# A change to a kernel

A Trainium2 kernel in raw Bass. Each change is traced through the code before it is run; then its result is given, and at the end why.

## The inputs

From the reference program:

~~~python
D_MODEL = 1024
BATCH = 1
SEQ = 256
DEPTH = 1
D_MIX = D_MODEL
GLA_HEADS = 4
GLA_DV = (D_MIX // 2) // GLA_HEADS
GLA_DK = GLA_DV // 2
GLA_LOWRANK = 16
GLA_TAU = 16.0
GLA_CHUNK = 16
ATT_HEADS = 8
ATT_HD = (D_MIX - GLA_HEADS * GLA_DV) // ATT_HEADS
DILATIONS = ((128, 1), (512, 4), (2048, 16))
ATT_BLOCK = 128
N_GROUPS = 4
EXPERTS_PER_GROUP = 8
N_EXPERTS = N_GROUPS * EXPERTS_PER_GROUP
TOP_K = 2
D_FF_EXPERT = 512
MOE_BLOCK = 128
EPS = 1e-6
GLA_QK = GLA_HEADS * GLA_DK
GLA_V = GLA_HEADS * GLA_DV
ATT_W = ATT_HEADS * ATT_HD
IN_SIZES = (GLA_QK, GLA_QK, GLA_V, GLA_V, GLA_LOWRANK, ATT_W, ATT_W, ATT_W)
IN_SPLITS = tuple(sum(IN_SIZES[:i + 1]) for i in range(len(IN_SIZES) - 1))
IN_COLS = sum(IN_SIZES)
CTX_LEN = 256
GRID_W = 64
CHUNK = 64
HG_DK = 128
HG_HEADS = D_MODEL // HG_DK
HG_DV = D_MODEL // HG_HEADS
HG_FDIM = HG_HEADS * HG_DK
HG_VDIM = HG_HEADS * HG_DV
ML_HEADS = 4
ML_DV = D_MODEL // ML_HEADS
ML_DK = ML_DV // 2
ML_QKDIM = ML_HEADS * ML_DK
def setup_inputs(seed=0):
    out = dict(first_inputs(seed))
    for name, value in second_inputs(seed + 1).items():
        if name != "x":
            out[name + "_2"] = value
    return out
def setup_inputs(seed=0):
    import zlib
    import numpy as np
    out = dict(_drawn_inputs(seed))
    spreads = {}
    factors = {'router_group_b': 6.566,
     'router_expert_b': 3.429,
     'ctx_2': 2.771,
     'b_ada_2': 2.693,
     'norm1_g_2': 8.0,
     'norm2_g_2': 11.787,
     'hg_lb_logits_2': 6.852,
     'hg_norm_g_2': 8.0,
     'ml_conv_b_2': 64.0,
     'ml_norm_g_2': 44.694,
     'b_group_2': 20.003,
     'b_router_2': 46.504,
     'final_norm_g_2': 7.995,
     'ml_conv_w_2': 6.702}
    for name, (base, spread) in spreads.items():
        noise = np.random.default_rng([zlib.crc32(name.encode()), seed]).standard_normal(out[name].shape)
        drawn = base * np.exp(spread * noise) if base else spread * noise
        out[name] = jnp.asarray(drawn.astype(out[name].dtype))
    for name, factor in factors.items():
        out[name] = (out[name] * factor).astype(out[name].dtype)
    return out
~~~

## The kernel

This version passes the check below. Parts that the changes do not touch are left out, as marked.

~~~python
from contextlib import ExitStack, contextmanager
import concourse.bass as bass
from concourse import mybir
ALU = mybir.AluOpType
ACT = mybir.ActivationFunctionType
AX_X = mybir.AxisListType.X
F32 = mybir.dt.float32
I32 = mybir.dt.int32
U8 = mybir.dt.uint8
P = 128
D = 1024
T = 256
TT = T // P
KD = D // P
# ... lines 15 to 23 left out
NE, NG, EPG = 32, 4, 8
FF = 512
KF = FF // P
SLOTS = 32
MAXBLK = 2 * T // SLOTS + NE
class Chain:
    def __init__(self, sem):
        self.sem, self.n = sem, 0
# ... lines 32 to 38 left out
def phase(nc, tag):
    sems = []
    with ExitStack() as st:
        def sb(name, shape, dt=F32):
            return st.enter_context(nc.sbuf_tensor(tag + name, shape, dt))
        def sem(name):
            sems.append(nc.alloc_semaphore(tag + name))
            return sems[-1]
        yield st, sb, sem
    nc.clear_and_free_semaphores(sems)
    nc.all_engine_barrier()
def setup(nc, stack):
# ... lines 51 to 54 left out
    c.ring = sb("weight_ring", [P, 6, KD * FF])
    c.h = sb("residual", [P, TT, D])
    c.ident = sb("ident", [P, P])
    c.ones = sb("ones", [P, P])
    c.neg_half = sb("neg_half", [P, 16])
# ... lines 60 to 70 left out
    c.ps = stack.enter_context(nc.psum_tensor("ps", [P, 8, BANK], F32))
    c.vch = Chain(stack.enter_context(nc.semaphore("vector_steps")))
# ... lines 73 to 102 left out
def piece(c, slot, n=FF, k=KD):
    return c.ring[:, slot, 0:k * n].rearrange("p (k n) -> p k n", k=k)
def load_one(c, sp, sems, u, which, W, e=None, third=None):
    e = bass.ds(u, 1) if e is None else e
    slot = 3 * u + which
    if which == 2:
        src = W[2][0, e].rearrange("o (p k) f -> p o (k f)", k=KF)
    else:
        src = W[which][0, e].rearrange("o (p k) f -> p o (k f)", k=KD)
    dst = c.ring[:, slot, :] if u < 2 else third[:, which, :]
    sp.dma_start(dst.rearrange("p (o n) -> p o n", o=1), src).then_inc(sems[slot], 16)
def load_cols(c, sp, sems, slot, w, a):
    sp.dma_start(piece(c, slot), w[0, :, a:a + 512].rearrange("(k p) n -> p k n", p=P)).then_inc(sems[slot], 16)
def row_view(ap, a, b, parts=P):
    return ap[0:1, a:b].to_broadcast([parts, b - a])
PT_GROUPS = [(it, jt, half) for it in range(TT) for jt in range(it + 1) for half in range(2)]
def mixer1(c, t, mod):
    nc, ps, h = c.nc, c.ps, c.h
    with phase(nc, "m1_") as (st, sb, sem):
# ... lines 122 to 128 left out
        stat = sb("stat", [P, 2, 16])
# ... lines 130 to 148 left out
        add = sb("add", [P, TT, T])
# ... lines 150 to 173 left out
        s_sq, s_stat, s_rstd, s_n = sem("squares"), sem("stat"), sem("rstd"), sem("normed")
# ... lines 175 to 209 left out
        def _(sp):
# ... lines 211 to 223 left out
            W = [t[x] for x in ("expert_w1", "expert_w3", "expert_w2")]
            for x in read_order[NX - 6:]:
                sp.wait_ge(*read(x))
                load_one(c, sp, c.s_e1, slots[x] // 3, slots[x] % 3, W)
        @block.gpsimd
        def _(pool):
            link = lambda ins: c.pch(pool, ins)
            pool.memset(c.neg_half[:], -0.5).then_inc(s_zero, 1)
# ... lines 232 to 238 left out
            pool.memset(c.ones[:], 1.0).then_inc(s_iota, 1)
            pool.wait_ge(s_stat, 1)
            pool.wait_ge(s_zero, 1)
            pool.tensor_tensor(stat[:, 1, 0:TT], stat[:, 0, 0:TT], c.neg_half[:, 0:TT], ALU.pow).then_inc(s_rstd, 1)
# ... lines 243 to 245 left out
            pool.dma_start(gn[:], row_view(t["gla_norm_g"], 0, GDV)).then_inc(s_gn, 16)
# ... lines 247 to 251 left out
            pool.tensor_tensor(stat[:, 1, 0:8], stat[:, 0, 0:8], c.neg_half[:, 0:8], ALU.pow).then_inc(s_orstd, 1)
        @block.tensor
        def _(pe):
# ... lines 255 to 287 left out
            def scores(it, heads, bank):
                w = (it + 1) * P
                for a in heads:
                    r = slice((a % 2) * 64, (a % 2) * 64 + 64)
# ... lines 292 to 295 left out
            def p_transposes(g):
                it, jt, half = PT_GROUPS[g]
# ... lines 298 to 302 left out
                for q in range(4):
                    last = pe.transpose(ps[:, g % 4, q * P:(q + 1) * P], src[:, half * 4 + q, jt * P:(jt + 1) * P], c.ident[:])
# ... lines 305 to 319 left out
            def level(l):
# ... lines 321 to 327 left out
                for hh in range(2):
                    for tile in range(TT if l < NLV else 1):
                        for par in range(2):
                            r = slice(par * 64, par * 64 + 64)
# ... lines 332 to 341 left out
            def mod_total(i):
                pe.wait_ge(s_mptk, i + 1)
                for q in range(4):
                    last = pe.matmul(ps[:, 6, (4 * i + q) * 2:(4 * i + q) * 2 + 2], mpart[:, i % 2, q * P:(q + 1) * P], pick[:],
                                     start=False, stop=(i == NP_ - 1 and q == 3), skip_group_check=True)
                last.then_inc(s_msum, 1)
            def mod_piece(i):
                pe.wait_ge(*has_come(ADA + i))
                if i == 0:
# ... lines 351 to 353 left out
                    pe.matmul(ps[:, 6, 0:2 * NC], brow[:], each[:].rearrange("p k r -> p (k r)"), start=True, stop=False, skip_group_check=True)
# ... lines 355 to 414 left out
            def merge(tt, half, ks):
                for k in ks:
                    last = pe.matmul(ps[:, 4 + 2 * half + tt, :], nT[:, k, tt * P:(tt + 1) * P], piece(c, slots[WO + half])[:, k, :],
                                     start=(k == 4), stop=(k == 3))
                return last
            for half in range(2):
                pe.wait_ge(*has_come(WO + half))
# ... lines 422 to 433 left out
            for tt in range(TT):
                pe.wait_ge(s_cT, tt + 1)
                for half in range(2):
                    merge(tt, half, range(4)).then_inc(s_mix, 1)
        @block.scalar
        def _(act):
# ... lines 440 to 446 left out
            act.activation(junk, h[:, 1, :], ACT.Square, accum_out=stat[:, 0, 1:2]).then_inc(s_sq, 1)
            act.wait_ge(s_rstd, 1)
            act.activation(n[:, 1, :], h[:, 1, :], ACT.Copy, scale=stat[:, 1, 1:2]).then_inc(s_n, 1)
# ... lines 450 to 503 left out
            for g, (it, jt, half) in enumerate(PT_GROUPS):
                act.wait_ge(s_PT, g + 1)
                hs = slice(half * 4, half * 4 + 4)
# ... lines 507 to 546 left out
        def _(dve):
# ... lines 548 to 550 left out
            dve.tensor_tensor_reduce(sq[:], h[:, 0, :], h[:, 0, :], 1.0, 0.0, ALU.mult, ALU.add, stat[:, 0, 0:1]).then_inc(s_sq, 1)
            dve.wait_ge(s_sq, 2)
            dve.tensor_scalar(stat[:, 0, 0:TT], stat[:, 0, 0:TT], 1.0 / D, EPS, ALU.mult, ALU.add).then_inc(s_stat, 1)
            dve.wait_ge(s_rstd, 1)
            dve.tensor_scalar(n[:, 0, :], h[:, 0, :], stat[:, 1, 0:1], None, ALU.mult).then_inc(s_n, 1)
# ... lines 556 to 591 left out
            def take_s1(half):
                dve.wait_ge(s_S, half + 2)
                for par in range(2):
                    a = 4 * half + par
                    ins = dve.tensor_tensor(S1[:, a:a + 3:2, :], ps[:, (2, 0)[half] + par, :].rearrange("p (q n) -> p q n", q=2),
# ... lines 597 to 622 left out
            for i in range(2):
                link(dve.tensor_tensor_scan(G[:, i, :], c.ones[:, 0:1].to_broadcast([P, T]), zT[:, i, :],
# ... lines 625 to 658 left out
            for i2 in range(TT):
# ... lines 660 to 662 left out
                link(dve.tensor_reduce(stat[:, 0, i2 * 4:i2 * 4 + 4], sq[:, 0:512].rearrange("p (a n) -> p a n", a=4), AX_X, ALU.add))
            dve.tensor_scalar(stat[:, 0, 0:8], stat[:, 0, 0:8], 1.0 / GDV, EPS, ALU.mult, ALU.add).then_inc(s_ostat, 1)
            dve.wait_ge(s_orstd, 1)
            dve.wait_ge(s_gn, 16)
            for i2 in range(TT):
                o = n[:, i2, 0:512].rearrange("p (a n) -> p a n", a=4)
                link(dve.tensor_tensor(o, o, stat[:, 1, i2 * 4:i2 * 4 + 4][:, :, None].to_broadcast([P, 4, P]), ALU.mult))
                link(dve.tensor_tensor(o, o, gn[:, None, :].to_broadcast([P, 4, P]), ALU.mult))
                dve.tensor_tensor(n[:, i2, 0:512], n[:, i2, 0:512], gr[:, i2, :], ALU.mult).then_inc(s_cat, 1)
            for tt in range(TT):
                for half in range(2):
                    dve.wait_ge(s_mix, 2 * tt + half + 1)
                    link(dve.tensor_tensor(h[:, tt, half * 512:half * 512 + 512], h[:, tt, half * 512:half * 512 + 512],
                                           ps[:, 4 + 2 * half + tt, :], ALU.add))
O_HQ, O_HF, O_HV, O_HG = 0, 1024, 3072, 4096
O_MQ, O_MV, O_MI, O_MG, O_P11, O_P12 = 5120, 6144, 7168, 7184, 8208, 9232
def context(c, t, sb, sem, nT, sq, wide):
    ps = c.ps
# ... lines 681 to 706 left out
    half = sb("ctx_w", [P, 2, KD * 256])
# ... lines 708 to 724 left out
    stat = sb("ctx_stat", [P, 2, TT])
# ... lines 726 to 735 left out
    s_sq, s_rs, s_gm, s_xn = sem("ctx_squares"), sem("ctx_rstd"), sem("ctx_gain"), sem("ctx_normed")
# ... lines 737 to 741 left out
    def sp_group(sp, g):
        a = cols[g]
        sp.dma_start(half[:, g % 2, :].rearrange("p (k n) -> p k n", k=KD),
# ... lines 745 to 760 left out
    def pool_start(pool):
        pool.wait_ge(c.s_small, SMALL)
        pool.tensor_scalar(mcol[:, 1, :], c.modc[:, 1, KD:2 * KD], 1.0, None, ALU.add).then_inc(s_gm, 1)
        pool.wait_ge(s_gm, 1)
        pool.tensor_tensor(mcol[:, 0, :], c.gain2[:, 0, :], mcol[:, 1, :], ALU.mult).then_inc(s_gm, 1)
        pool.wait_ge(s_sq, 2)
        pool.tensor_scalar(stat[:, 0, :], stat[:, 0, :], 1.0 / D, EPS, ALU.mult, ALU.add).then_inc(s_rs, 1)
        pool.wait_ge(s_rs, 1)
        pool.tensor_tensor(stat[:, 1, :], stat[:, 0, :], c.neg_half[:, 0:TT], ALU.pow).then_inc(s_rs, 1)
    def act_squares(act):
        act.wait_ge(s_x, 16)
        for tt in range(TT):
            act.activation(wideF, xc[:, tt, :], ACT.Square, accum_out=stat[:, 0, tt:tt + 1]).then_inc(s_sq, 1)
            if tt == 0:
                act.wait_ge(s_sq, 1)
    def act_scale(act):
        act.wait_ge(s_rs, 2)
        for tt in range(TT):
            act.activation(xc[:, tt, :], xc[:, tt, :], ACT.Copy, scale=stat[:, 1, tt:tt + 1]).then_inc(s_xn, 1)
# ... lines 780 to 786 left out
    def act_rows(act):
        act.wait_ge(s_gm, 2)
# ... lines 789 to 858 left out
    def pe_main(pe, i):
# ... lines 860 to 863 left out
        w = half[:, g % 2, :].rearrange("p (k n) -> p k n", k=KD)
# ... lines 865 to 867 left out
        for j in range(2):
# ... lines 869 to 874 left out
            if kind in ("mv", "hv"):
                mm = pe.matmul(o, c.ones[0:1, :], brow[:, g % 2, :], start=False, stop=True)
# ... lines 877 to 931 left out
        link = lambda ins: c.vch(dve, ins)
        link(dve.memset(Vm[:, :, MDV:VW], 1.0))
        dve.memset(Xc, 0.0).then_inc(s_pad, 1)
    def dve_step(dve, i):
        link = lambda ins: c.vch(dve, ins)
# ... lines 937 to 946 left out
        if i == 2:
            dve.wait_ge(s_ln, 1)
            link(dve.tensor_tensor(LF, LF, az, ALU.subtract))
            one = c.ones[0:MH, 0:1].to_broadcast([MH, T])
# ... lines 951 to 982 left out
        if i in at_step and groups[at_step[i]][0] in ("mk", "hf"):
# ... lines 984 to 997 left out
            else:
# ... lines 999 to 1002 left out
                for j in range(2):
# ... lines 1004 to 1006 left out
                    link(dve.tensor_tensor_scan(fs, fs, c.ones[:, 0:1].to_broadcast([P, T]), 1.0, ALU.mult, ALU.mult))
# ... lines 1008 to 1016 left out
def moe(c, t, w, last):
    nc, ps, h = c.nc, c.ps, c.h
    with phase(nc, w["tag"]) as (st, sb, sem):
        NR = NG + NE
        STATIC = NE - 2
        SETS = w["sets"]
        TURNS = STATIC // SETS
        mod = w.get("mod")
        gain, shift = c.egain, c.eshift
        if mod is not None:
# ... lines 1027 to 1031 left out
        stat = sb("stat", [P, 2, 4])
# ... lines 1033 to 1035 left out
        rb = sb("rb", [P, NR])
        gl = sb("group_logits", [P, TT, NG])
        el = sb("expert_logits", [P, TT, NE])
        tri = sb("tri", [P, P])
# ... lines 1040 to 1045 left out
        ghot = sb("ghot", [P, TT, NG])
        gtmp = sb("gtmp", [P, TT, NG])
# ... lines 1048 to 1050 left out
        both = sb("both", [P, TT, NE])
# ... lines 1052 to 1057 left out
        nblk = sb("nblk", [P, NE])
        nblk_i = sb("nblk_i", [P, NE], I32)
        cum = sb("cum", [P, NE])
        base = sb("base", [P, NE])
        cmp = sb("cmp", [1, MAXBLK - NE, NE])
        eid = sb("eid", [1, MAXBLK - NE])
        eid_i = sb("eid_i", [1, MAXBLK], I32)
        npair = sb("npair", [1, 1])
        npair_i = sb("npair_i", [1, 1], I32)
        wide = sb("wide", [P, 8, P])
        srow = sb("srow", [P, 2, T])
        wrow = sb("wrow", [P, 2, T])
        sp_ = sb("slot_of_partition", [P, 1])
        Gt = sb("Gt", [P, TT, SLOTS])
        Gtmp = sb("Gtmp", [P, TT, SLOTS])
        GwT = sb("GwT", [P, T])
        Gw2 = sb("Gw2", [P, T])
        xg = sb("xg", [P, KD, SLOTS])
        xT = sb("xT", [P, KD, SLOTS])
        act_g = sb("act_g", [P, P])
        g = sb("g", [P, KF, 32])
        gT = sb("gT", [P, KF, 32])
# ... lines 1080 to 1086 stand in the diff
        s_hot, s_pos, s_slot, s_rows, s_rtk = (sem(x) for x in ("hot", "pos_done", "slots", "rows_done", "rows_taken"))
        parts = sq[:, 0:T]
        s_table, s_pad, s_part, s_ptk = sem("block_table"), sem("router_padded"), sem("logit_parts"), sem("parts_taken")
        sems = w["sems"]
        s_w1, s_w3, s_w2 = (sems[x::3] for x in range(3))
        s_half = [sem(f"second_half_in{j}") for j in range(4)]
        third = sb("third_set", [P, 3, KD * FF]) if SETS == 3 else None
        s_up, s_gather, s_comb, s_xm, s_down = (sem(x) for x in (
            "up_done", "gather_done", "combine_done", "x_scaled", "down_done"))
        s_silu, s_xg, s_y = sem("silu_done"), sem("x_transposed"), sem("y_taken")
        s_g, s_gT, s_Gt, s_xT, s_Gw = (sem(x) for x in ("g_ready", "gT_ready", "Gt_ready", "xT_ready", "Gw_ready"))
        s_vo = sem("vector_order")
        s_sum, s_end = sem("end_squares"), sem("end_rows")
        s_out = sem("out_done")
        VO = 5 if x is None else 6
        W = [t[w[x]] for x in ("w1", "w3", "w2")]
        acc = lambda tt, a, b: ps[:, a:b, tt * 256:(tt + 1) * 256]
        def count(eng):
            eng.wait_ge(s_table, 1)
            return eng.value_load(npair_i[0:1, 0:1], min_val=1, max_val=(MAXBLK - STATIC) // 2)
        block = st.enter_context(nc.Block())
        @block.sync
# ... lines 1109 to 1126 stand in the diff
                    sp.dma_start(gate_m[32 * m:32 * m + 32, :], row_view(mod, at, at + 256, 32)).then_inc(s_gm, 16)
            for which in w["late"]:
                load_one(c, sp, sems, 1, which, W)
# ... lines 1130 to 1137 stand in the diff
                sp.wait_ge(s_up, done)
                for half in range(2):
                    cs = slice(half * KD * FF // 2, (half + 1) * KD * FF // 2)
                    for which in range(2):
                        sp.dma_start(c.ring[:, 3 * u + which, cs].rearrange("p (o n) -> p o n", o=1),
                                     W[which][0, e].rearrange("o (p k) f -> p o (k f)", k=KD)[:, :, cs]).then_inc((sems[3 * u + which], s_half[2 * u + which])[half], 16)
                sp.wait_ge(s_down, done)
                load_one(c, sp, sems, u, 2, W, e)
            pairs = count(sp)
            er = sp.alloc_register(w["tag"] + "expert")
            def expert_of(i):
                sp.load(er, eid_i[0:1, bass.ds(i, 1)])
                return bass.ds(sp.snap(er), 1)
            with sp.Fori(0, pairs) as q:
                for u in range(2):
                    load_last(u, expert_of(2 * q + (STATIC + u)), 2 * q + (STATIC + u - 1))
            if last:
                o = t["out"].rearrange("b (t p) d -> p (b t) d", p=P)
                for tt in range(TT):
                    sp.wait_ge(s_end, tt + 1)
                    sp.dma_start(o[:, tt, :], n[:, tt, :]).then_inc(s_out, 16)
                sp.wait_ge(s_out, 16 * TT)
            else:
                sp.wait_ge(s_up, 2 * pairs + STATIC)
                for p in (0, 1, 3):
                    m2_load(c, sp, t, p)
                sp.wait_ge(s_down, 2 * pairs + STATIC)
                m2_load(c, sp, t, 2)
        @block.gpsimd
        def _(pool):
# ... lines 1168 to 1181 stand in the diff
            pool.tensor_tensor(stat[:, 1, 0:TT], stat[:, 0, 0:TT], c.neg_half[:, 0:TT], ALU.pow).then_inc(s_rstd, 1)
        @block.tensor
        def _(pe):
            pe.wait_ge(s_n, 2)
            for b in range(4):
                for q in range(4):
# ... lines 1188 to 1194 stand in the diff
                    pe.wait_ge((s_nTa, s_nTd)[(k // 2) % 2], k // 4 + 1)
                j = k % 2
                mm = pe.matmul(ps[RW * j:RW * j + RW, 4, 0:T], rw[:, k, :], nT[:, k, :], start=(k < 2), stop=(k >= KD - 2))
            mm.then_inc(s_part, 1)
            pe.wait_ge(s_g, 1)
            for tt in range(TT):
                mm = pe.matmul(ps[:, 5, tt * RW:(tt + 1) * RW], parts[:, tt * P:(tt + 1) * P], halves, start=True, stop=True)
            mm.then_inc(s_lg, 1)
            def residual():
                for m in range(4):
                    mm = pe.matmul(ps[:, m, :].rearrange("p (t n) -> p t n", t=TT), c.ident[:], h[:, :, m * 256:(m + 1) * 256],
                              start=True, stop=False, skip_group_check=True)
                mm.then_inc(s_comb, 1)
            if x is not None:
# ... lines 1209 to 1219 stand in the diff
                        mm = pe.matmul(ps[32 * j:32 * j + 32, 5, 0:256], Gt[:, tt, :], n[:, tt, j * 256:(j + 1) * 256],
                                       start=(tt == 0), stop=(tt == TT - 1))
                mm.then_inc(s_gather, 1)
            def combine():
                for tt in range(TT):
                    for m in range(4):
                        r = slice(32 * m, 32 * m + 32)
                        mm = pe.matmul(ps[:, m, tt * 256:(tt + 1) * 256], GwT[r, tt * P:(tt + 1) * P], y[r, :],
                                       start=False, stop=False, skip_group_check=True)
                mm.then_inc(s_comb, 1)
            pe.wait_ge(s_Gt, 1)
            gather()
            def expert(i, q, u):
                here = c.ring[:, 3 * u:3 * u + 3, :] if u < 2 else third[:]
                w13 = here[:, 0:2, :].rearrange("p w (k f) -> p w k f", k=KD)
                w2 = here[:, 2, :].rearrange("p (k f) -> p k f", k=KF)
                known = isinstance(i, int)
                pe.wait_ge(s_xT, i + 1)
                pe.wait_ge(s_g, i + 1)
                for k in range(KD):
# ... lines 1240 to 1245 stand in the diff
                            pe.wait_ge(s_w3[u], 16 * q + (16 * TURNS + 16))
                        else:
                            pe.wait_ge(s_half[2 * u], 16 * q + 16)
                            pe.wait_ge(s_half[2 * u + 1], 16 * q + 16)
                    for j in range(4):
# ... lines 1251 to 1256 stand in the diff
                    if x is not None:
                        x.pe_taken(pe)
                    residual()
                elif x is not None and known:
                    x.pe_early(pe, i)
                pe.wait_ge(s_Gt, i + 2)
                pe.wait_ge(s_y, i + 1)
                gather()
                if not first:
                    pe.wait_ge(s_Gw, i + 1)
                    combine()
                    if x is not None and known and not second:
                        x.pe_main(pe, i)
                pe.wait_ge(s_gT, i + 1)
                pe.wait_ge(s_xg, i + 2)
                pe.wait_ge(s_w2[u], 16 * q + 16 if known else 16 * q + (16 * TURNS + 16))
                for j in range(KF):
                    for m in range(4):
                        mm = pe.matmul(ps[32 * m:32 * m + 32, 5, 0:256], gT[:, j, :],
                                       w2[:, j, m * 256:(m + 1) * 256], start=(j == 0), stop=(j == KF - 1))
                mm.then_inc(s_down, 1)
                if first:
# ... lines 1279 to 1282 left out
                if x is not None and second:
# ... lines 1284 to 1287 left out
            for i in range(STATIC):
                expert(i, i // SETS, i % SETS)
            pairs = count(pe)
            with pe.Fori(0, pairs) as q:
                for u in range(2):
                    expert(2 * q + (STATIC + u), q, u)
            pe.wait_ge(s_Gw, 2 * pairs + (STATIC + 1))
            pe.wait_ge(s_y, 2 * pairs + (STATIC + 1))
            combine()
        @block.scalar
        def _(act):
            junk = nT[:, 0:4].rearrange("p k n -> p (k n)")
            act.activation(junk, h[:, 1, :], ACT.Square, accum_out=stat[:, 0, 1:2]).then_inc(s_sq, 1)
            act.wait_ge(s_rstd, 1)
            act.activation(n[:, 1, :], h[:, 1, :], ACT.Copy, scale=stat[:, 1, 1:2]).then_inc(s_n, 1)
            act.wait_ge(c.s_gain, w["gains"])
            for b in (0, 2):
                act.wait_ge(s_tr, b + 1)
                for k in (2 * b, 2 * b + 1):
                    src = ps[:, b, (k % 2) * T:(k % 2 + 1) * T]
                    if mod is None:
# ... lines 1309 to 1312 left out
            if x is not None:
# ... lines 1314 to 1317 left out
            if x is not None:
# ... lines 1319 to 1321 left out
            gated = ACT.Silu if x is None else ACT.Sigmoid
            act.activation(act_g[:], c.ones[:], gated).then_inc(s_y, 1)
            def expert(i):
                known = isinstance(i, int)
                act.wait_ge(s_up, i + 1)
# ... lines 1327 to 1329 left out
                if x is not None and known:
# ... lines 1331 to 1335 left out
                second = known and i == 1
                if x is not None and second:
                    take_y()
                    x.act_gates(act)
                if x is not None and known:
                    x.act_main(act, i)
                if mod is None and not second:
                    take_y()
            for i in range(STATIC):
                expert(i)
            pairs = count(act)
            with act.Fori(0, pairs) as q:
                for u in range(2):
                    expert(2 * q + (STATIC + u))
            act.wait_ge(s_comb, 2 * pairs + (STATIC + 1))
            for tt in range(TT):
                act.activation(nT[:, 4 * tt:4 * tt + 3, :], acc(tt, 0, 3), ACT.Square, accum_out=part[:, tt, 0:1]).then_inc(s_sum, 1)
            if not last:
                for tt in range(TT):
                    act.wait_ge(s_end, tt + 1)
                    act.activation(n[:, tt, :], h[:, tt, :], ACT.Square, accum_out=c.hsq[:, tt:tt + 1]).then_inc(s_out, 1)
        @block.vector
        def _(dve):
            link = lambda ins: c.vch(dve, ins)
            dve.tensor_tensor_reduce(sq[:], h[:, 0, :], h[:, 0, :], 1.0, 0.0, ALU.mult, ALU.add, stat[:, 0, 0:1]).then_inc(s_sq, 1)
            dve.wait_ge(s_sq, 2)
            dve.tensor_scalar(stat[:, 0, 0:TT], stat[:, 0, 0:TT], 1.0 / D, EPS, ALU.mult, ALU.add).then_inc(s_stat, 1)
            dve.wait_ge(s_rstd, 1)
            dve.tensor_scalar(n[:, 0, :], h[:, 0, :], stat[:, 1, 0:1], None, ALU.mult).then_inc(s_n, 1)
            dve.wait_ge(c.s_gain, w["gains"])
            for b in (1, 3):
                dve.wait_ge(s_tr, b + 1)
                for k in (2 * b, 2 * b + 1):
                    src = ps[:, b, (k % 2) * T:(k % 2 + 1) * T]
                    if mod is None:
                        ins = dve.tensor_scalar(nT[:, k, :], src, gain[:, 0, k:k + 1], None, ALU.mult)
# ... lines 1372 to 1378 stand in the diff
                dve.transpose(xg[:], ps[:, 5, 0:256].rearrange("p (s k) -> p k s", k=KD)).then_inc(s_xg, 1)
                dve.wait_ge(s_xg, j + 1)
                if mod is None:
                    dve.tensor_tensor(xT[:], xg[:], by_k(gain), ALU.mult).then_inc(s_xT, 1)
                else:
                    dve.tensor_tensor(xT[:], xg[:], by_k(gain), ALU.mult).then_inc(s_xm, 1)
                    dve.wait_ge(s_xm, j + 1)
                    dve.tensor_tensor(xT[:], xT[:], by_k(shift), ALU.add).then_inc(s_xT, 1)
            dve.wait_ge(s_part, 1)
            dve.tensor_copy(parts, ps[:, 4, 0:T]).then_inc(s_g, 1)
            dve.wait_ge(s_lg, 1)
            logits = ps[:, 5, 0:TT * RW].rearrange("p (t n) -> p t n", t=TT)
            dve.tensor_tensor(gl[:], logits[:, :, 0:NG], rb[:, None, 0:NG].to_broadcast([P, TT, NG]), ALU.add).then_inc(s_lgtk, 1)
            dve.tensor_tensor(el[:], logits[:, :, NE:RW], rb[:, None, NG:NR].to_broadcast([P, TT, NE]), ALU.add).then_inc(s_lgtk, 1)
            dve.wait_ge(s_lgtk, 2)
            dve.wait_ge(s_iota, 1)
            wide_of = lambda x, m: x[:, :, None].to_broadcast([P, TT, m])
            row_of = lambda x, m: x[:, None, 0:m].to_broadcast([P, TT, m])
            def first_max(vals, m, vmax, tmp, idx, onehot):
                link(dve.tensor_reduce(vmax, vals, AX_X, ALU.max))
                link(dve.tensor_tensor(tmp, vals, wide_of(vmax, m), ALU.is_lt))
                link(dve.scalar_tensor_tensor(tmp, tmp, 1000.0, row_of(ie, m), ALU.mult, ALU.add))
                link(dve.tensor_reduce(idx, tmp, AX_X, ALU.min))
                link(dve.tensor_tensor(onehot, row_of(ie, m), wide_of(idx, m), ALU.is_equal))
            first_max(gl[:], NG, gm[:], gtmp[:], gidx[:], ghot[:])
            dve.tensor_tensor(gtmp[:], gl[:], wide_of(gm, NG), ALU.subtract).then_inc(s_gd, 1)
            link(dve.tensor_scalar(ghot[:], ghot[:], 1.0, 1e30, ALU.subtract, ALU.mult))
            by_group = lambda v: v[:].rearrange("p t (g e) -> p (t g) e", g=NG)
            link(dve.tensor_tensor(by_group(em), by_group(el), ghot[:].rearrange("p t g -> p (t g)")[:, :, None].to_broadcast([P, TT * NG, EPG]), ALU.add))
            first_max(em[:], NE, topv[:, 0, :], etmp[:], topi[:], hot[:, 0])
            link(dve.scalar_tensor_tensor(em[:], hot[:, 0], -3e30, em[:], ALU.mult, ALU.add))
            first_max(em[:], NE, topv[:, 1, :], etmp[:], topi[:], hot[:, 1])
            dve.tensor_tensor(both[:], hot[:, 0], hot[:, 1], ALU.add).then_inc(s_hot, 1)
            dve.tensor_tensor(gate[:, 0, :], topv[:, 1, :], topv[:, 0, :], ALU.subtract).then_inc(s_vd, 1)
            dve.wait_ge(s_ge, 1)
            link(dve.tensor_reduce(gprob[:], gtmp[:], AX_X, ALU.add))
            link(dve.tensor_scalar(ip_i[:], ip_i[:], SLOTS - 1, None, ALU.bitwise_and))
            dve.wait_ge(s_pos, 1)
            link(dve.tensor_copy(pos[:], ps[:, 4, 0:2 * NE].rearrange("p (t e) -> p t e", t=TT)))
# ... lines 1418 to 1423 stand in the diff
            link(dve.tensor_scalar(nblk[:], nblk_i[:], 1.0, None, ALU.subtract))
            link(dve.tensor_tensor_scan(cum[:], c.ones[:, 0:NE], nblk[:], 0.0, ALU.mult, ALU.add))
            link(dve.tensor_tensor(base[:], cum[:], nblk[:], ALU.subtract))
            link(dve.tensor_tensor(base[:], base[:], ie[:], ALU.subtract))
            take_x(0)
            link(dve.tensor_scalar(base[:], base[:], float(SLOTS), float(SLOTS * (NE - 1)), ALU.mult, ALU.add))
            link(dve.tensor_scalar(over[:], pos[:], float(SLOTS), None, ALU.is_ge))
            link(dve.tensor_tensor(over[:], over[:], row_of(base, NE), ALU.mult))
            link(dve.scalar_tensor_tensor(pos[:], row_of(ie, NE), float(SLOTS), pos[:], ALU.mult, ALU.add))
            link(dve.tensor_tensor(pos[:], pos[:], over[:], ALU.add))
            for ch in range(2):
                link(dve.tensor_tensor(etmp[:], hot[:, ch], pos[:], ALU.mult))
                link(dve.tensor_reduce(slot[:, ch, :], etmp[:], AX_X, ALU.add))
            def one_hots(link):
                for tt in range(TT):
                    ins = dve.tensor_scalar(Gtmp[:, tt, :], ie[:], slot[:, 0, tt:tt + 1], None, ALU.is_equal)
                link(ins)
                for tt in range(TT):
                    ins = dve.scalar_tensor_tensor(Gt[:, tt, :], ie[:], slot[:, 1, tt:tt + 1], Gtmp[:, tt, :], ALU.is_equal, ALU.add)
                ins.then_inc(s_Gt, 1)
            dve.wait_ge(s_ve, 1)
            link(dve.tensor_scalar(gate[:, 0, :], gate[:, 1, :], 1.0, None, ALU.add))
# ... lines 1446 to 1455 left out
            link(dve.tensor_scalar(slot[:], slot[:], -float(SLOTS), None, ALU.add))
# ... lines 1457 to 1459 left out
            link(dve.tensor_scalar(slot[:], slot[:], -float(SLOTS), None, ALU.add))
            link(dve.tensor_copy(sp_[:], ip_i[:]))
            def rows():
                dve.wait_ge(s_rows, 1)
                if x is not None:
# ... lines 1465 to 1468 left out
            def block_table():
# ... lines 1470 to 1472 left out
                link(dve.tensor_scalar(eid_i[:, NE:], eid[:], float(NE - 1), None, ALU.min))
                link(dve.tensor_copy(eid_i[:, 0:NE], ie[0:1, :]))
                link(dve.tensor_scalar(npair[:], cum[0:1, NE - 1:NE], float(NE + 1 - STATIC), None, ALU.add))
                link(dve.tensor_copy(npair_i[:], npair[:]))
                dve.tensor_scalar(npair_i[:], npair_i[:], 1, None, ALU.logical_shift_right).then_inc(s_table, 1)
            def expert(i):
# ... lines 1479 to 1482 left out
                if x is not None:
# ... lines 1484 to 1506 left out
                step(VO - 1, dve.tensor_scalar(slot[:], slot[:], -float(SLOTS), None, ALU.add))
                dve.wait_ge(s_Gw, i + 2)
                step(VO, dve.tensor_scalar(sp_[:], sp_[:], float(SLOTS), None, ALU.add))
                if x is not None and isinstance(i, int):
# ... lines 1511 to 1513 left out
                if mod is not None:
                    dve.wait_ge(s_down, i + 1)
                    dve.tensor_tensor(y[:], ps[:, 5, 0:256], gate_m[:], ALU.mult).then_inc(s_y, 1)
            if mod is not None:
                dve.wait_ge(s_gm, 64)
            for i in range(STATIC):
                expert(i)
            pairs = count(dve)
            with dve.Fori(0, pairs) as q:
                for u in range(2):
                    expert(2 * q + (STATIC + u))
            dve.wait_ge(s_comb, 2 * pairs + (STATIC + 1))
# ... lines 1526 to 1530 left out
            link(dve.tensor_reduce(stat[:, 0, 0:TT], part[:], AX_X, ALU.add))
            dve.tensor_scalar(stat[:, 0, 0:TT], stat[:, 0, 0:TT], 1.0 / D, EPS, ALU.mult, ALU.add).then_inc(s_stat, 1)
            dve.wait_ge(s_rstd, 2)
            dve.wait_ge(s_frow, 16)
            by_m = lambda ap: ap.rearrange("p (m n) -> p m n", m=4)
            for tt in range(TT):
                dst = n[:, tt, :] if last else h[:, tt, :]
                dve.scalar_tensor_tensor(by_m(dst), acc(tt, 0, 4), stat[:, 1, tt:tt + 1], by_m(frow[:]), ALU.mult, ALU.mult).then_inc(s_end, 1)
# ... lines 1539 to 1544 left out
def mixer2(c, t, mod):
    nc, ps, h = c.nc, c.ps, c.h
    with phase(nc, "m2_") as (st, sb, sem):
# ... lines 1548 to 1552 left out
        S, C, mctx, lb, oml = c.S, c.C, c.mctx, c.lb, c.oml
# ... lines 1554 to 1557 left out
        FT = sb("FT", [P, 4128 + 2048])
# ... lines 1559 to 1561 left out
        s4, s5 = c.ring[:, 4, :], c.ring[:, 5, :]
# ... lines 1563 to 1574 left out
        gate_in = FT[:, 0:4 * D].rearrange("p (t h n) -> p t h n", t=TT, h=2)[:, :, 1, :]
# ... lines 1576 to 1597 left out
        stat = sb("stat", [P, 2, 16])
# ... lines 1599 to 1603 left out
        tri = sb("tri", [P, 2, P])
# ... lines 1605 to 1609 left out
        s_gm, s_stat, s_rstd, s_n, s_tr, s_nT, s_nTp = (sem(a) for a in ("gain", "stat", "rstd", "normed", "n_tr", "nT", "nT_permuted"))
# ... lines 1611 to 1618 left out
        s_tri, s_kq, s_mbk, s_mx, s_E, s_pt, s_num, s_r, s_cmb = (sem("ml_" + a) for a in (
            "tri", "kq", "M_row", "max_done", "E", "PT", "num", "r", "combined"))
# ... lines 1621 to 1626 left out
        def queries_of(l, x, tile):
# ... lines 1628 to 1630 left out
            return bass.AP(at.tensor, at.offset, [list(at.ap[0])] + [r_ for r_ in runs if r_[1] > 1])
# ... lines 1632 to 1656 left out
        def _(sp):
# ... lines 1658 to 1660 left out
            W = [t[x] for x in ("w_gate_2", "w_up_2", "w_down_2")]
            sp.wait_ge(s_B, 8)
            load_one(c, sp, c.s_e2, 0, 2, W)
            load_one(c, sp, c.s_e2, 1, 0, W)
            sp.wait_ge(s_yt, 8)
            load_one(c, sp, c.s_e2, 1, 1, W)
            sp.wait_ge(s_eg, 1)
            load_one(c, sp, c.s_e2, 1, 2, W)
            sp.wait_ge(s_out, 2)
            load_one(c, sp, c.s_e2, 0, 0, W)
            sp.wait_ge(s_out, 4)
            load_one(c, sp, c.s_e2, 0, 1, W)
        @block.gpsimd
        def _(pool):
            link = lambda ins: c.pch(pool, ins)
            b = t["b_in_2"]
            def bias_row(q):
                a = M2_PIECES[(6, 7, 8, 9, 12, 13, 14, 15)[q]][1]
                pool.dma_start(bv[:, q % 2, :], row_view(b, a, a + 512)).then_inc(s_bv[q % 2], 16)
            pool.tensor_scalar(mcol[:, 1, :], c.modc[:, 0, KD:2 * KD], 1.0, None, ALU.add).then_inc(s_gm, 1)
            pool.wait_ge(s_gm, 1)
            pool.tensor_tensor(mcol[:, 0, :], mcol[:, 0, :], mcol[:, 1, :], ALU.mult).then_inc(s_gm, 1)
            pool.wait_ge(s_stat, 1)
            pool.tensor_tensor(stat[:, 1, 0:TT], stat[:, 0, 0:TT], c.neg_half[:, 0:TT], ALU.pow).then_inc(s_rstd, 1)
            pool.dma_start(hrow, row_view(t["hg_norm_g_2"], 0, D)).then_inc(s_hrow, 16)
            bias_row(0)
            bias_row(1)
            link(pool.memset(tri[:], 1.0))
            pool.affine_select(out=tri[:, 0, :], in_=tri[:, 0, :], compare_op=ALU.is_ge, fill=0.0, base=0,
                               pattern=[[1, P]], channel_multiplier=-1).then_inc(s_tri, 1)
            pool.affine_select(out=tri[:, 1, :], in_=tri[:, 1, :], compare_op=ALU.is_ge, fill=0.0, base=0,
# ... lines 1692 to 1707 left out
            pool.tensor_tensor(stat[:, 1, :], stat[:, 0, :], c.neg_half[:], ALU.pow).then_inc(s_yr, 1)
            pool.wait_ge(s_y, 2)
            pool.dma_start(grow_m, row_view(t["ml_norm_g_2"], 0, D)).then_inc(s_grow, 16)
# ... lines 1711 to 1718 left out
            pool.tensor_tensor(mstat[:, 1, :], mstat[:, 0, :], c.neg_half[:, 0:8], ALU.pow).then_inc(s_ymr, 1)
            pool.dma_start(g1, row_view(mod, 2 * D, 3 * D)).then_inc(s_g1, 16)
# ... lines 1721 to 1726 left out
        def _(pe):
# ... lines 1728 to 1758 left out
            def unit(m):
# ... lines 1760 to 1768 left out
                for q in range(4):
                    x = hg * 4 + q
                    for tile in range(TT):
                        o = ps[:, 2 * (m % 3) + tile, q * P:(q + 1) * P]
                        this, other = slice(tile * P, (tile + 1) * P), slice(P - tile * P, T - tile * P)
# ... lines 1774 to 1812 left out
            for hg in range(2):
                for tile in range(TT):
                    this = slice(tile * P, (tile + 1) * P)
# ... lines 1816 to 1881 left out
            for m, (d, a) in enumerate(munits):
# ... lines 1883 to 1885 left out
                for tile in range(TT):
                    this = slice(tile * P, (tile + 1) * P)
# ... lines 1888 to 1917 left out
            for half in range(2):
                w = arrived(pe, 24 + half)
                for tile in range(TT):
                    for k in range(KD):
                        mm = pe.matmul(ps[:, 4 + 2 * half + tile, :], yT[:, k, tile * P:(tile + 1) * P], w[:, k, :],
# ... lines 1923 to 1925 left out
        def _(act):
            act.wait_ge(s_gm, 2)
# ... lines 1928 to 1951 left out
            for l in range(2, NLV):
                for hg in range(2):
                    act.wait_ge(s_kr, 2 * (l - 2) + hg + 1)
                    hs = slice(hg * 4, hg * 4 + 4)
# ... lines 1956 to 1961 left out
            act.activation(gate, gate_in, ACT.Silu).then_inc(s_silu, 1)
# ... lines 1963 to 2028 left out
        def _(dve):
            link = lambda ins: c.vch(dve, ins)
            dve.tensor_scalar(stat[:, 0, 0:TT], c.hsq[:], 1.0 / D, EPS, ALU.mult, ALU.add).then_inc(s_stat, 1)
            dve.wait_ge(s_rstd, 1)
            for tt in range(TT):
                dve.tensor_scalar(n[:, tt, :], h[:, tt, :], stat[:, 1, tt:tt + 1], None, ALU.mult).then_inc(s_n, 1)
# ... lines 2035 to 2064 left out
            def heads(hg):
                return slice(hg * 4, hg * 4 + 4)
# ... lines 2067 to 2088 left out
            def tokens(j):
# ... lines 2090 to 2093 left out
                cs = slice((q % 2) * 512, (q % 2) * 512 + 512)
                dst = V[:, tile, cs] if j < 4 else gate_in[:, tile, cs]
                dve.tensor_tensor(dst, ps[:, 6 + j % 2, :], bv[:, q % 2, :], ALU.add).then_inc(s_ttk, 1)
                if tile == 1:
                    dve.wait_ge(s_ttk, j + 1)
                    dve.tensor_copy(mark[:], c.ones[:, 0:1]).then_inc(s_bvu, 1)
# ... lines 2100 to 2156 left out
            one = c.ones[0:MH, 0:1].to_broadcast([MH, T])
# ... lines 2158 to 2167 left out
            for hg in range(2):
                for tile in range(TT):
# ... lines 2170 to 2173 left out
                    link(dve.tensor_reduce(stat[:, 0, tile * 8 + hg * 4:tile * 8 + hg * 4 + 4],
                                           sqs.rearrange("p (a n) -> p a n", a=4), AX_X, ALU.add))
            dve.tensor_scalar(stat[:, 0, :], stat[:, 0, :], 1.0 / HDV, EPS, ALU.mult, ALU.add).then_inc(s_ys, 1)
# ... lines 2177 to 2182 left out
            for tile in range(TT):
                yv = y[:, tile, :].rearrange("p (a n) -> p a n", a=HH)
                link(dve.tensor_tensor(yv, yv, stat[:, 1, tile * 8:tile * 8 + 8][:, :, None].to_broadcast([P, HH, HDV]), ALU.mult))
# ... lines 2186 to 2188 left out
            def values(j):
# ... lines 2190 to 2200 left out
                if tile == 1 and q < 2:
                    dve.wait_ge(s_vtk, j + 1)
                    dve.tensor_copy(mark[:], c.ones[:, 0:1]).then_inc(s_bvu, 1)
# ... lines 2204 to 2226 left out
            for m, (d, a) in enumerate(munits):
# ... lines 2228 to 2231 left out
                for tile in range(TT):
                    this = slice(tile * P, (tile + 1) * P)
                    ins = dve.tensor_tensor(e[:, tile, this], e[:, tile, this], tri[:, d, :], ALU.mult)
# ... lines 2235 to 2261 left out
            for tile in range(TT):
                for a in range(MH):
                    hv = slice(a * MDV, (a + 1) * MDV)
# ... lines 2265 to 2283 left out
            for half in range(2):
                cs = slice(half * 512, half * 512 + 512)
                for tile in range(TT):
                    dve.wait_ge(s_out, 2 * half + tile + 1)
                    link(dve.tensor_tensor(hx, ps[:, 4 + 2 * half + tile, :], g1[:, cs], ALU.mult))
                    link(dve.tensor_tensor(h[:, tile, cs], h[:, tile, cs], hx, ALU.add))
EXPERTS_1 = dict(tag="e1_", g="norm2_g", gw="router_group_w", gb="router_group_b", ew="router_expert_w",
                 eb="router_expert_b", w1="expert_w1", w3="expert_w3", w2="expert_w2", fg="final_norm_g")
EXPERTS_2 = dict(tag="e2_", g="norm2_g_2", gw="w_group_2", gb="b_group_2", ew="w_router_2",
                 eb="b_router_2", w1="w_gate_2", w3="w_up_2", w2="w_down_2", fg="final_norm_g_2")
def two_blocks(nc, t, mod):
    with ExitStack() as stack:
        c = setup(nc, stack)
        mixer1(c, t, mod)
        with ExitStack() as st:
# ... lines 2299 to 2302 left out
            moe(c, t, dict(EXPERTS_1, sets=2, gains=GAIN, sems=c.s_e1, late=(0, 1), context=True), False)
            mixer2(c, t, mod)
        moe(c, t, dict(EXPERTS_2, sets=3, gains=3 * GAIN, mod=mod[0:1, :], sems=c.s_e2, late=()), True)
# ... lines 2306 to 2327 left out
~~~

## The check

Each version is built for the chip and then run in the instruction-level simulator with its race detector on. The run must end, and the outputs must be finite and agree with the reference within bounds. A version can fail by a data race, a semaphore race, a deadlock, NaN or inf, wrong values, a read of memory that it has not written, or a refusal by the build. The simulator fills memory that was never written with NaN and refuses most reads of bytes that still belong to an earlier tile.

## Change 1, to the kernel above

~~~diff
--- before.py
+++ after.py
@@ -1080,7 +1080,8 @@
         halves = gT[:, 0:2, :].rearrange("p a n -> p (a n)")
         y = sb("y", [P, 256])
         x = context(c, t, sb, sem, nT, sq, wide) if "context" in w else None
-        s_router, s_frow, s_gm = sem("router_in"), sem("final_row_in"), sem("gate_in")
+        s_router, s_rb, s_frow, s_gm = sem("router_in"), sem("router_bias_in"), sem("final_row_in"), sem("gate_in")
+        s_first, s_uph, s_tot = [sem(f"first_half_in{j}") for j in range(2)], sem("half_up_done"), sem("totals_done")
         s_sq, s_stat, s_rstd, s_n = sem("squares"), sem("stat"), sem("rstd"), sem("normed")
         s_tr, s_nTa, s_nTd, s_lg, s_lgtk = sem("tr"), sem("nT_even"), sem("nT_odd"), sem("lg_done"), sem("lg_taken")
         s_gd, s_ge, s_vd, s_ve, s_iota = (sem(x) for x in ("gdiff", "gexp", "vdiff", "vexp", "iota"))
@@ -1109,18 +1110,26 @@
         def _(sp):
             sp.dma_start(rw[:, :, NE:RW], t[w["ew"]][0].rearrange("(k p) e -> p k e", p=P)).then_inc(s_router, 16)
             sp.dma_start(rw[:, :, 0:NG], t[w["gw"]][0].rearrange("(k p) e -> p k e", p=P)).then_inc(s_router, 16)
-            sp.dma_start(rb[:, 0:NG], row_view(t[w["gb"]], 0, NG)).then_inc(s_router, 16)
-            sp.dma_start(rb[:, NG:NR], row_view(t[w["eb"]], 0, NE)).then_inc(s_router, 16)
             if x is not None:
                 x.sp_start(sp)
             def load_expert(u, e, done):
-                if done is not None:
-                    sp.wait_ge(s_up, done)
-                load_one(c, sp, sems, u, 0, W, e, third)
-                load_one(c, sp, sems, u, 1, W, e, third)
+                if done == 1:
+                    for half in range(2):
+                        sp.wait_ge((s_uph, s_up)[half], 1)
+                        cs = slice(half * KD * FF // 2, (half + 1) * KD * FF // 2)
+                        for which in range(2):
+                            sp.dma_start(c.ring[:, which, cs].rearrange("p (o n) -> p o n", o=1),
+                                         W[which][0, e].rearrange("o (p k) f -> p o (k f)", k=KD)[:, :, cs]).then_inc((s_first, sems)[half][which], 16)
+                else:
+                    if done is not None:
+                        sp.wait_ge(s_up, done)
+                    load_one(c, sp, sems, u, 0, W, e, third)
+                    load_one(c, sp, sems, u, 1, W, e, third)
                 if done is not None:
                     sp.wait_ge(s_down, done)
                 load_one(c, sp, sems, u, 2, W, e, third)
+            for i in range(2, SETS):
+                load_expert(i, bass.ds(i, 1), None)
             if mod is not None:
                 for m in range(4):
                     at = 5 * D + m * 256
@@ -1130,8 +1139,8 @@
             if x is not None:
                 x.sp_late(sp)
             sp.dma_start(frow[:], t[w["fg"]].rearrange("(o d) -> o d", o=1).to_broadcast([P, D])).then_inc(s_frow, 16)
-            for i in range(2, STATIC):
-                load_expert(i % SETS, bass.ds(i, 1), i - SETS + 1 if i >= SETS else None)
+            for i in range(SETS, STATIC):
+                load_expert(i % SETS, bass.ds(i, 1), i - SETS + 1)
                 if x is not None:
                     x.sp_step(sp, i)
             def load_last(u, e, done):
@@ -1168,14 +1177,16 @@
             link = lambda ins: c.pch(pool, ins)
             pool.memset(rw[:, :, NG:NE], 0.0).then_inc(s_pad, 1)
             pool.tensor_tensor(halves, c.ident[:, 0:RW], c.ident[:, RW:P], ALU.add).then_inc(s_pad, 1)
+            pool.wait_ge(s_stat, 1)
+            pool.tensor_tensor(stat[:, 1, 0:TT], stat[:, 0, 0:TT], c.neg_half[:, 0:TT], ALU.pow).then_inc(s_rstd, 1)
+            pool.dma_start(rb[:, 0:NG], row_view(t[w["gb"]], 0, NG)).then_inc(s_rb, 16)
+            pool.dma_start(rb[:, NG:NR], row_view(t[w["eb"]], 0, NE)).then_inc(s_rb, 16)
             link(pool.iota(ie[:], [[1, NE]], base=0, channel_multiplier=0, allow_small_or_imprecise_dtypes=True))
             link(pool.iota(ibx[:], [[1, MAXBLK - NE]], base=0, channel_multiplier=0, allow_small_or_imprecise_dtypes=True))
             link(pool.iota(ip_i[:], [[0, 1]], base=0, channel_multiplier=1))
             link(pool.memset(tri[:], 1.0))
             pool.affine_select(out=tri[:], in_=tri[:], compare_op=ALU.is_gt, fill=0.0, base=0,
                                pattern=[[1, P]], channel_multiplier=-1).then_inc(s_iota, 1)
-            pool.wait_ge(s_stat, 1)
-            pool.tensor_tensor(stat[:, 1, 0:TT], stat[:, 0, 0:TT], c.neg_half[:, 0:TT], ALU.pow).then_inc(s_rstd, 1)
             if x is not None:
                 x.pool_start(pool)
             pool.wait_ge(s_stat, 2)
@@ -1188,7 +1199,7 @@
                     k, tt = 2 * b + q // 2, q % 2
                     mm = pe.transpose(ps[:, b, q * P:(q + 1) * P], n[:, tt, k * P:(k + 1) * P], c.ident[:])
                 mm.then_inc(s_tr, 1)
-            pe.wait_ge(s_router, 64)
+            pe.wait_ge(s_router, 32)
             pe.wait_ge(s_pad, 2)
             for k in range(KD):
                 if k % 2 == 0:
@@ -1209,11 +1220,10 @@
                 x.pe_transposes(pe)
             pe.wait_ge(s_hot, 1)
             pe.wait_ge(s_iota, 1)
-            pe.matmul(ps[:, 4, 0:NE], tri[:], both[:, 0, :], start=True, stop=True)
-            pe.matmul(ps[:, 4, NE:2 * NE], c.ones[:], both[:, 0, :], start=True, stop=False)
-            pe.matmul(ps[:, 4, NE:2 * NE], tri[:], both[:, 1, :], start=False, stop=True)
-            pe.matmul(ps[:, 4, 2 * NE:3 * NE], c.ones[:], both[:, 0, :], start=True, stop=False)
-            pe.matmul(ps[:, 4, 2 * NE:3 * NE], c.ones[:], both[:, 1, :], start=False, stop=True).then_inc(s_pos, 1)
+            pe.matmul(ps[:, 4, 0:2 * NE], tri[:], both[:].rearrange("p t e -> p (t e)"), start=True, stop=False, skip_group_check=True)
+            pe.matmul(ps[:, 4, NE:2 * NE], c.ones[:], both[:, 0, :], start=False, stop=True, skip_group_check=True).then_inc(s_pos, 1)
+            pe.matmul(ps[:, 4, 2 * NE:3 * NE], c.ones[:], both[:, 0, :], start=True, stop=False, skip_group_check=True)
+            pe.matmul(ps[:, 4, 2 * NE:3 * NE], c.ones[:], both[:, 1, :], start=False, stop=True, skip_group_check=True).then_inc(s_tot, 1)
             def gather():
                 for tt in range(TT):
                     for j in range(4):
@@ -1240,6 +1250,9 @@
                     if known and k == 0:
                         pe.wait_ge(s_w1[u], 16 * q + 16)
                         pe.wait_ge(s_w3[u], 16 * q + 16)
+                        if i == SETS:
+                            pe.wait_ge(s_first[0], 16)
+                            pe.wait_ge(s_first[1], 16)
                     elif not known and k % 4 == 0:
                         if k == 0:
                             pe.wait_ge(s_w1[u], 16 * q + (16 * TURNS + 16))
@@ -1251,6 +1264,8 @@
                         mm = pe.matmul(ps[32 * j:32 * j + 32, 4, 0:256].rearrange("p (w f) -> p w f", w=2),
                                        xT[:, k, :], w13[:, :, k, j * P:(j + 1) * P],
                                        start=(k == 0), stop=(k == KD - 1))
+                    if known and i == 0 and k == KD // 2 - 1:
+                        mm.then_inc(s_uph, 1)
                 mm.then_inc(s_up, 1)
                 first, second = known and i == 0, known and i == 1
                 if first:
@@ -1372,7 +1387,7 @@
                     else:
                         ins = dve.tensor_scalar(nT[:, k, :], src, gain[:, 0, k:k + 1], shift[:, 0, k:k + 1], ALU.mult, ALU.add)
                 ins.then_inc(s_nTd, 1)
-            dve.wait_ge(s_router, 64)
+            dve.wait_ge(s_rb, 32)
             by_k = lambda v: v[:, 1, :, None].to_broadcast([P, KD, SLOTS])
             def take_x(j):
                 dve.wait_ge(s_gather, j + 1)
@@ -1418,6 +1433,7 @@
             for tt in range(TT):
                 ins = dve.tensor_scalar(Gt[:, tt, :], ie[:], pos[:, tt, 0:1], both[:, tt, 0:1], ALU.is_equal, ALU.mult)
             ins.then_inc(s_Gt, 1)
+            dve.wait_ge(s_tot, 1)
             link(dve.tensor_scalar(nblk[:], ps[:, 4, 2 * NE:3 * NE], float(SLOTS - 1), float(SLOTS), ALU.add, ALU.max))
             link(dve.tensor_copy(nblk_i[:], nblk[:]))
             link(dve.tensor_scalar(nblk_i[:], nblk_i[:], SLOTS.bit_length() - 1, None, ALU.logical_shift_right))
~~~

### Trace

1. Hunks in order.
 - Semaphores: adds `s_rb`, `s_first` (two), `s_uph`, `s_tot`; no buffer grows.
 - SP: the `rb` loads leave; `load_expert` with `done == 1` splits ring slots 0 and 1 into halves; experts 2..SETS-1 load before `gate_m`; the loop starts at SETS.
 - Pool: `pow` into `stat[:, 1]` moves ahead of the iotas; the two `rb` DMAs move to Pool on `s_rb`.
 - PE router: `s_router` 64 becomes 32.
 - PE positions: five matmuls in bank 4 become four; `s_pos` is raised after the second, `s_tot` after the fourth.
 - PE expert: extra waits on `s_first` at `i == SETS`; `s_uph` raised at expert 0, k = 3.
 - DVE: waits `s_rb` 32, and `s_tot` before `nblk`.

2. Are the new semaphores cleaned up? All five come from `sem(...)`, which appends to the list that the phase clears after its block. Each has a waiter: `s_rb` and `s_tot` on DVE, `s_first` on PE, `s_uph` on SP. The total number of semaphores cannot be formed from the printed lines; five more is small growth.

3. SP, context phase, SETS = 2. `range(2, 2)` is empty. The loop's first trip is i = 2, u = 0, done = 1. Half 0 waits `s_uph` 1 and loads columns 0..2047 of slots 0 and 1, which in the layout `(k f)` with FF = 512 are k = 0..3. Can PE still be reading them? Expert 0 raises `s_uph` on the last matmul of k = KD//2 - 1 = 3, and the tensor page states that matmuls complete in program order. Columns 2048..4095 are k = 4..7 and wait for `s_up` 1. The two boundaries agree.

4. Counts for expert 2. Second-half DMAs add 16 to `sems[0]` and `sems[1]`, so `s_w1[0]` goes 16 to 32, and PE at q = 1 waits 16*1+16 = 32. First halves add 16 each to `s_first[0]` and `s_first[1]`, both awaited at 16 when `i == SETS`. Each semaphore has one DMA in flight here. A middle trip, i = 4: done = 3, ordinary path, `s_w1[0]` 48 against 16*2+16 = 48. Last trip, i = 29: u = 1, q = 14, target 240 = 15 loads of 16. The dynamic targets start from 16*TURNS+16, and the load count per set has not changed.

5. SP, second phase, SETS = 3. i = 2 is loaded with done None, so `None == 1` is false and `load_one` fills `third` through `sems[6..8]`. `third` has no earlier user in the phase, and the previous phase ended in a barrier. Loop first trip i = 3: u = 0, done = 1; PE has `i == 3` with q = 1, target 32. i = 4: u = 1, done = 2. Last, i = 29: u = 2, done = 27. Could SP hang? Expert 0's weights and x do not depend on the awaited `s_uph`, so PE reaches k = 3. The later `gate_m` issue only delays; DVE still waits `s_gm` 64.

6. Pool and `rb`. The pow waits `s_stat` 1, which DVE raises after both squares; neither needs Pool's iotas, so the move creates no cycle. `c.neg_half` was written in an earlier phase. Two DMAs bring `s_rb` to 32, all of them awaited, so both have landed before `gl` and `el` read `rb`. `rb` spans 0:4 and 4:36, all written. The two loads into `rw` give 32, the full total PE awaits, and PE does not read `rb`. The memset of `rw` columns 4..31 is still covered by `s_pad` 2. The iotas remain chained and `s_iota` is still raised last.

7. Values in bank 4. `tri` against `both` as 64 columns writes 0:64 with start=True: tile 0 positions in 0:32, tile 1 in 32:64. The second matmul adds `ones` times tile 0 to 32:64 with start=False, where the bits are set by the first. The third, start=True at 64:96, clears the bank's bits but no data, and nothing accumulates on 0:64 afterwards. The fourth adds where the third set bits. Sums match the old ones. The operand shapes are legal: `both` is contiguous, 64 columns, one bank.

8. Who touches bank 4 once `s_pos` is 1? PE's next instructions, with no wait between, are:
 `pe.matmul(ps[:, 4, 2 * NE:3 * NE], c.ones[:], both[:, 0, :], start=True, ...)` and its partner, which alone raises `s_tot`. DVE runs `dve.wait_ge(s_pos, 1)` and then `link(dve.tensor_copy(pos[:], ps[:, 4, 0:2 * NE]...))`. The wait on `s_tot` stands later, after the `Gt` loop. So is the copy ordered against matmuls three and four? No semaphore does it: PE waits for nothing from DVE there, and DVE has not waited for `s_tot`. The bytes are disjoint, columns 0..63 against 64..95, yet both accesses span partitions 0..127 of bank 4. The PSUM page of the Trainium skill says a TensorE write and a VectorE read on one bank and quadrant at once raise `PSUM_COLLISION` even at disjoint columns. Before the change one `s_pos` after the last matmul excluded this. It stands open as a bank conflict.

9. Other uses near it. Does DVE overwrite `both` while matmuls three and four read it? Between copy and `s_tot` it writes only `pos` and `Gt`, and reads `both`. Is `nblk` safe? It reads 64:96 after `s_tot`. Expert 0's write to bank 4 waits `s_xT` 1, which comes from `take_x(0)` after the `nblk` read. `gather` writes bank 5, whose logits were read long before. None of these fails.

10. How firm is step 8? The kernel elsewhere separates engines by bank: ACT takes transposes in banks 0 and 2, DVE in 1 and 3. Whether the race detector works per bank or per byte is not shown by the code; if per byte, nothing else found would stop this version. The lack of order exists on every run of both phases, and the matmuls follow the increment directly, so overlap is likely.

11. Weighing: loads, counts, router sums and Pool reordering close. The one remaining fault is the unordered PE write and DVE read in bank 4 after the early `s_pos`. The forecast is a report of a PSUM bank conflict, met in the first expert phase at the `pos` copy.

Verdict before the run: it fails with a data race (chance of passing: 36 in 100).

### Result

The version failed with a data race.

~~~text
PsumBankConflict: PSUM bank conflict (core 0): DVE READ(ps) and the earlier PE WRITE(ps) both use PSUM bank 4, partitions 0-31, and nothing orders them: the earlier instruction is PE instruction #546 and engine DVE is only synchronized with PE instructions through #544.
Prior Instruction I-1551 :  PE Matmult out=[dt.float32@ps_set+2112:[[4096, 128], [1, 32]]] in=[dt.float32@e1_both_set+32:[[64, 128], [1, 32]], dt.float32@ones_set:[[128, 128], [1, 128]]] start_tensor_calc=False stop_tensor_calc=True tile_size=(128, 128) tile_position=(0, 0)  update:S[e1_totals_done]++1
Current Instruction I-5033 : DVE TensorCopy wait:S[e1_pos_done]>=1 out=[dt.float32@e1_pos_set:[[64, 128], [1, 64]]] in=[dt.float32@ps_set+2048:[[4096, 128], [1, 64]]]  update:S[vector_steps]++1
~~~

## Trying a fix

Step 8 found it: PE #546, writing from 2112 = 2048 + 64 into bank 4, is the fourth matmul; DVE's wait reaches only #544, the `s_pos` raiser. The repair must hold matmuls three and four until `pos` is copied; a semaphore on that copy keeps the early `s_pos`.

~~~diff
--- before.py
+++ after.py
@@ -1083,4 +1083,5 @@
         s_router, s_rb, s_frow, s_gm = sem("router_in"), sem("router_bias_in"), sem("final_row_in"), sem("gate_in")
         s_first, s_uph, s_tot = [sem(f"first_half_in{j}") for j in range(2)], sem("half_up_done"), sem("totals_done")
+        s_poscopy = sem("positions_copied")
         s_sq, s_stat, s_rstd, s_n = sem("squares"), sem("stat"), sem("rstd"), sem("normed")
         s_tr, s_nTa, s_nTd, s_lg, s_lgtk = sem("tr"), sem("nT_even"), sem("nT_odd"), sem("lg_done"), sem("lg_taken")
@@ -1223,4 +1224,5 @@
             pe.matmul(ps[:, 4, 0:2 * NE], tri[:], both[:].rearrange("p t e -> p (t e)"), start=True, stop=False, skip_group_check=True)
             pe.matmul(ps[:, 4, NE:2 * NE], c.ones[:], both[:, 0, :], start=False, stop=True, skip_group_check=True).then_inc(s_pos, 1)
+            pe.wait_ge(s_poscopy, 1)
             pe.matmul(ps[:, 4, 2 * NE:3 * NE], c.ones[:], both[:, 0, :], start=True, stop=False, skip_group_check=True)
             pe.matmul(ps[:, 4, 2 * NE:3 * NE], c.ones[:], both[:, 1, :], start=False, stop=True, skip_group_check=True).then_inc(s_tot, 1)
@@ -1430,5 +1432,6 @@
             link(dve.tensor_scalar(ip_i[:], ip_i[:], SLOTS - 1, None, ALU.bitwise_and))
             dve.wait_ge(s_pos, 1)
-            link(dve.tensor_copy(pos[:], ps[:, 4, 0:2 * NE].rearrange("p (t e) -> p t e", t=TT)))
+            dve.tensor_copy(pos[:], ps[:, 4, 0:2 * NE].rearrange("p (t e) -> p t e", t=TT)).then_inc(s_poscopy, 1)
+            dve.wait_ge(s_poscopy, 1)
             for tt in range(TT):
                 ins = dve.tensor_scalar(Gt[:, tt, :], ie[:], pos[:, tt, 0:1], both[:, tt, 0:1], ALU.is_equal, ALU.mult)
~~~

PE writes columns 64 to 95 only after DVE's copy has completed, and DVE reads them after `s_tot`, so bank 4 is ordered both ways. DVE's own wait on `s_poscopy` orders the `Gt` reads of `pos`, as the chain likely did. No cycle arises: the copy needs only `s_pos`, raised earlier. One more semaphore is a small cost. What remains is a fault later in the run, such as in the split ring loads, that the first report hid. Chance of passing: 88 in 100.

The patched version passed the check.

The pass confirms that holding matmuls three and four until `pos` is copied orders bank 4; the patched version was not run on a chip. It cures the fault and keeps the early `s_pos`, giving up the overlap of the copy with the totals. Placing the totals after `pe.wait_ge(s_Gt, 1)` should also do, though it was not run. Holding the two matmuls is not the only repair: `dve.wait_ge(s_tot, 1)` ahead of the copy would order the bank too, but would take back what the early `s_pos` is for. The copy needs more than `s_pos`: `dve.wait_ge(s_ge, 1)` precedes it; the run ended, so no cycle arose. What the chain does is a guess at left-out lines.

## Why change 1 failed

The deciding rule, in the Trainium skill's PSUM page, is that two engines on one bank and quadrant need an order, whatever the columns. Before the change a single `s_pos` on the last of five matmuls gave it. A chip would be harmed if the accesses overlap in time: that page reports `PSUM_COLLISION` and wrong data in colliding reads, disjoint columns included. Not run on a chip.

The trace in hindsight. The forecast was right, and step 8 decided it. Step 10 left open whether the checker works per bank or per byte; the report on disjoint columns, which names bank 4 and partitions 0-31, settles that between two engines on one PSUM bank and quadrant it does not work per byte. That overlap in time is likely, as step 10 adds, was not shown: the report speaks only of missing order, and when DVE reaches the copy also depends on its wait on `s_ge`. The patched version keeps the split loads, the moved `rb` DMAs and the early pow, so the closings in steps 3 to 6 stand under this check. Step 2 left the total of semaphores unformed; the build accepted the five and the one that the repair adds.

To carry over. When one completion semaphore after a run of matmuls is split so that a reader starts earlier, list the matmuls still to come after the early increment and check that none writes a PSUM bank and quadrant which the reader touches, even at other columns, unless waits order the two.
